# Two-layer trunk mixing linear, sparse and latent attention, with an MLP

A Trainium2 kernel in raw Bass, and a series of changes to it. Each change is traced through the code, then its result is given.

The kernel runs two layers over 512 tokens, each with input projections, three kinds of attention, an output projection and a squared-ReLU MLP, while the activations `x` stay in SBUF. Weights arrive as 96 units per layer through two `raw` slots loaded by the sync engine; the scalar engine's `split` writes a high part into `wh`, the vector engine's `low_part` writes the remainder into `wl`, and the tensor engine multiplies with both. Eight PSUM banks are reused in the order of `USES`, each with one semaphore for fills and one for reads. Every other hand-over between engines, and most hand-overs within one engine, goes through a counting semaphore whose wait value is computed by `Sem.at` or written as a literal. A layer index multiplied by the semaphore's increments per layer keeps the counts aligned across both layers.

## The inputs

The reference program's inputs, by name, type and shape:

~~~text
x: float32 [1, 512, 1024]
attn_norm: float32 [2, 1024]
w_in: float32 [2, 1024, 2968]
gla_gate_up: float32 [2, 16, 256]
gla_gate_bias: float32 [2, 256]
gla_out_norm: float32 [2, 4, 128]
dsa_q_norm: float32 [2, 64]
dsa_k_norm: float32 [2, 64]
dsa_out_norm: float32 [2, 4, 64]
mla_q_latent_norm: float32 [2, 192]
mla_kv_latent_norm: float32 [2, 128]
mla_w_uq: float32 [2, 192, 384]
mla_w_ukv: float32 [2, 128, 512]
mla_q_norm: float32 [2, 96]
mla_k_norm: float32 [2, 96]
mla_out_norm: float32 [2, 4, 64]
w_out: float32 [2, 1024, 1024]
mlp_norm: float32 [2, 1024]
w_up: float32 [2, 1024, 4096]
w_down: float32 [2, 4096, 1024]
~~~

## The kernel

This version passes the check below. Parts that the changes do not touch are left out, as marked.

~~~python
from contextlib import ExitStack
import numpy as np
import concourse.bass as bass
from concourse import mybir
F32 = mybir.dt.float32
F32R = mybir.dt.float32r
ALU = mybir.AluOpType
ACT = mybir.ActivationFunctionType
P = 128
T = 512
D = 1024
KB = D // P
TB = T // P
DEPTH = 2
D_FF = 4096
EPS = 1e-6
NEG = -1e30
TAKEN = -3e38
GLA_H, GLA_DK, GLA_DV, RANK, TAU, CHUNK = 4, 64, 128, 16, 16.0, 64
H, DH = 4, 64
IDX_H, IDX_D = 8, 32
TOPK = min(256, T // 4)
SEL_AT = {1: 0, 2: 2 * P, 3: 5 * P, 4: 9 * P}
Q_RANK, KV_RANK, NOPE, ROPE = 192, 128, 64, 32
QK = NOPE + ROPE
NCHUNK = T // CHUNK
_WIDTHS = [256, 256, 512, 512, RANK, 256, 256, 256, IDX_H * IDX_D, IDX_D, IDX_H, Q_RANK, KV_RANK, ROPE]
_C = np.concatenate([[0], np.cumsum(_WIDTHS)]).tolist()
GQ, GK, GV, GG, GLR, DQ, DK, DV, IQ, IK, IW, CQ, CKV, KR, D_IN = _C
UNITS = ["iq0", "iq1", "small", "dv", "dv", "dv", "cq", "ckv", "dq0", "dq1", "dk0", "dk1",
         "gq0", "gq1", "gk0", "gk1", "gg0", "gg1", "gg2", "gg3", "gv", "gv", "gv", "gv"]
N_IN = len(UNITS)
N_OUT = KB
GROUPS = D_FF // (8 * P)
N_MLP = GROUPS * 16
N_UNIT = N_IN + N_OUT + N_MLP
AHEAD = 2
DVW = H * DH + IDX_H + RANK
DV_BLOCKS = [(0, 3), (3, 6), (6, 8)]
G_ATTN, G_MLP, G_BIAS, G_GLA, G_DQ, G_DK, G_DSA, G_QLAT, G_KVLAT, G_MQ, G_MK, G_MLA = (
    0, 8, 16, 18, 22, 23, 24, 26, 28, 29, 30, 31)
W_GATE = 33
W_UQ = W_GATE + 256
W_UKV = W_UQ + 2 * H * QK
N_PAR = W_UKV + H * (NOPE + DH)
C_ID = 0
C_BLK = C_ID + P
C_ROT = C_BLK + P
C_EPS = C_ROT + ROPE
C_GM = C_EPS + 1
C_CAUSAL = C_GM + CHUNK
C_SCAN = C_CAUSAL + T
C_COS = C_SCAN + T
C_SIN = C_COS + T
N_CONST = C_SIN + T
class Sem:
    def __init__(self, ctx, nc, name, per, start=0):
        self.sem = ctx.enter_context(nc.semaphore(name))
        self.per, self.start = per, start
    def at(self, layer, k):
        return self.sem, layer * self.per + (self.start + k + 1)
USES = (
    [("iq0", 0), ("xstat", 6), ("iq1", 1), ("rcol", 7), ("small", 0),
     ("dv0", 4), ("dv1", 5), ("dv2", 6), ("dv3", 7), ("cq", 1), ("glr", 6)]
    + [(f"rel{i}", 2 + i % 2) for i in range(3 * IDX_H)]
    + [("ckv", 0), ("gz0", 4), ("gz1", 5), ("dq0", 1), ("cqst", 6), ("ckvst", 7)]
    + [("dq1", 0), ("dqst0", 2), ("mq0", 4), ("dk0", 1), ("mqst0", 6), ("mrot0", 7)]
# ... lines 68 to 83 left out
NO_FILL = ("mo0", "mo1", "do0", "do1")
class Banks:
    def __init__(self, ctx, nc):
        self.place, self.per, self.fills = {}, [0] * 8, [0] * 8
        for name, b in USES:
            self.place[name] = (b, self.per[b], self.fills[b])
            self.per[b] += 1
            self.fills[b] += name not in NO_FILL
        self.t = [ctx.enter_context(nc.psum_tensor(f"bank{b}", [P, T], F32)) for b in range(8)]
        self.fill = [ctx.enter_context(nc.semaphore(f"bank{b}_filled")) for b in range(8)]
        self.free = [ctx.enter_context(nc.semaphore(f"bank{b}_freed")) for b in range(8)]
    def __getitem__(self, name):
        return self.t[self.place[name][0]]
    def filled(self, l, name):
        b, _, k = self.place[name]
        return self.fill[b], l * self.fills[b] + (k + 1)
    def vacant(self, l, name):
        b, k, _ = self.place[name]
        return self.free[b], l * self.per[b] + k
    def freed(self, l, name):
        b, k, _ = self.place[name]
        return self.free[b], l * self.per[b] + (k + 1)
    def on_fill(self, name):
        return self.fill[self.place[name][0]], 1
    def on_read(self, name):
        return self.free[self.place[name][0]], 1
NORMS = (["cqst", "ckvst", "dqst0", "mqst0", "dqst1", "mqst1", "dkst0", "mqst2", "dkst1", "mqst3"]
         + [f"mkst{h}" for h in range(H)] + [f"gst{h}" for h in range(GLA_H)]
         + ["most0", "most1", "dost0", "dost1"])
N_NORM = len(NORMS)
VEC_LINKS = 400
ACT_LINKS = 2
def build_trunk(nc, x_in, stream, params, consts, out):
    with ExitStack() as ctx:
        base = nc.sbuf_base if isinstance(nc.sbuf_base, int) else nc.sbuf_base()
        slab = ctx.enter_context(nc.sbuf_tensor("slab", [P, 207 * 256], F32))
# ... lines 120 to 122 left out
        def place(name, shape, dt=F32, at=None):
            words = int(np.prod(shape[1:]))
            off = cursor[0] if at is None else at
            if at is None:
                cursor[0] += (4 * words + 31) // 32 * 32
                assert cursor[0] <= base + 207 * 1024, (name, cursor[0] - base)
            t = nc.alloc_sbuf_tensor_at(name, list(shape), dt, offset=off)
            return t, off
        x, _ = place("x", [P, KB, T])
        xgh, _ = place("xgh", [P, KB, T], F32R)
# ... lines 133 to 172 left out
        rcol, _ = place("rcol", [P, TB])
        iws, _ = place("iws", [P, 3, IDX_H])
        m8, _ = place("m8", [P, 3, 8])
        mx, _ = place("mx", [P, 2, H * TB])
# ... lines 177 to 184 left out
        def causal(qb):
            return con[:, C_CAUSAL + (TB - 1 - qb) * P:C_CAUSAL + T]
        def gain(c, lo=0, hi=P):
            return par[lo:hi, c:c + 1]
        B = Banks(ctx, nc)
        def S(name, per=1, start=0):
            return Sem(ctx, nc, name, per, start)
        x_loaded = ctx.enter_context(nc.semaphore("x_loaded"))
        const_loaded = ctx.enter_context(nc.semaphore("const_loaded"))
        par_loaded = ctx.enter_context(nc.semaphore("par_loaded"))
        raw_loaded = [ctx.enter_context(nc.semaphore(f"raw_loaded{i}")) for i in range(2)]
        out_stored = ctx.enter_context(nc.semaphore("out_stored"))
        hi_ready = S("hi_ready", N_UNIT)
        lo_ready = S("lo_ready", N_UNIT, start=1)
        token_spent = S("token_spent", 5)
        x_ready = S("x_ready", 8 * GROUPS, start=8)
        xh_ready = S("xh_ready", 2 * KB)
        xl_ready = S("xl_ready", 2 * KB)
        sq_ready = S("sq_ready", 2 * KB)
        sq_summed = S("sq_summed", 2 * KB)
        rb_ready = S("rb_ready", 2)
        ones_ready = S("ones_ready", 0)
        zeroed = S("zeroed", 5)
        ik_ready = S("ik_ready", 4)
        kr_ready = S("kr_ready")
        rel_used = S("rel_used", 3 * IDX_H)
        gate_ready = S("gate_ready", 2)
        decay_ready = S("decay_ready", 2)
        exp_ready = S("exp_ready", 2)
        nsq_ready = S("nsq_ready", N_NORM)
        nrs_ready = S("nrs_ready", N_NORM)
        nrs_used = S("nrs_used", N_NORM, start=1)
        krsq_ready = S("krsq_ready")
        krg_ready = S("krg_ready")
        qg_ready = S("qg_ready", H)
        kend_ready = S("kend_ready", 2)
        gexp_ready = S("gexp_ready", GLA_H)
        gg_ready = S("gg_ready", GLA_H)
        lg_ready = S("lg_ready", 2 * H * TB)
        p_ready = S("p_ready", 2 * H * TB)
        pn_ready = S("pn_ready", 2 * H * TB)
        weighed = S("weighed", 2 * H * TB, start=1)
        mixf_ready = S("mixf_ready", KB)
        mixh_ready = S("mixh_ready", KB)
        mix_ready = S("mix_ready", KB)
        up_filled = [S(f"up_filled{b}", GROUPS * 4) for b in range(2)]
        up_freed = [S(f"up_freed{b}", GROUPS * 4) for b in range(2)]
        dn_filled = [S(f"down_filled{b}", GROUPS * 4) for b in range(2)]
        dn_freed = [S(f"down_freed{b}", GROUPS * 4) for b in range(2)]
        hh_ready = S("hh_ready", GROUPS * 8)
        hid_ready = S("hid_ready", GROUPS * 8)
        hl_ready = S("hl_ready", GROUPS * 8, start=1)
        vec_chain = S("vec_chain", VEC_LINKS)
        act_chain = S("act_chain", ACT_LINKS)
        block = ctx.enter_context(nc.Block())
        def unit_done(l, u):
            if u >= N_IN:
                return B.filled(l, f"out{u - N_IN}")
            if UNITS[u] == "dv":
                return B.filled(l, "dv3") if u == 5 else token_spent.at(l, u - 3)
            if UNITS[u] == "gv":
                return B.filled(l, "gv3") if u == 23 else token_spent.at(l, u - 20 + 2)
            return B.filled(l, UNITS[u])
        passed = ctx.enter_context(nc.semaphore("passed"))
        def alone(eng):
            eng.sem_inc(passed, 1)
        def norm_index(name):
            return NORMS.index(name)
        REL = [(qb, h) for qb in (3, 2, 1) for h in range(IDX_H)]
        def scores_of(qb):
            return sel[:, SEL_AT[qb]:SEL_AT[qb + 1]]
        @block.sync
        def _(sp):
            sp.dma_start(x[:], x_in).then_inc(x_loaded, 16)
            with sp.Fori(0, (DEPTH * N_UNIT + AHEAD) // 2) as i:
                for s in range(2):
                    sp.wait_ge(lo_ready.sem, 2 * i + s)
                    sp.dma_start(raw[:, s], stream[2 * i + s]).then_inc(raw_loaded[s], 16)
            for d in range(KB):
                sp.wait_ge(*x_ready.at(DEPTH, d - KB))
                sp.dma_start(out[:, d], x[:, d]).then_inc(out_stored, 16)
            sp.wait_ge(out_stored, 16 * KB)
        @block.gpsimd
        def _(pool):
            pool.memset(ones[:], 1.0).then_inc(ones_ready.sem, 1)
            def sum_squares(l, half):
                for k in range(KB):
                    e = half * KB + k
                    pool.wait_ge(*sq_ready.at(l, e))
                    if k == 0:
                        alone(pool)
                        op = pool.tensor_copy(lnb[:], sqb[:, k % 2])
                    else:
                        pool.wait_ge(*sq_summed.at(l, e - 1))
                        op = pool.tensor_tensor(lnb[:], lnb[:], sqb[:, k % 2], ALU.add)
                    op.then_inc(sq_summed.sem, 1)
            with pool.Fori(0, DEPTH) as l:
                pool.wait_ge(*xl_ready.at(l, -1))
                pool.dma_start(par[:], params[l]).then_inc(par_loaded, 16)
                sum_squares(l, 0)
                pool.wait_ge(*x_ready.at(l, -1))
                alone(pool)
                pool.memset(ikp[:], 0.0).then_inc(zeroed.sem, 1)
                pool.memset(dqp[:], 0.0).then_inc(zeroed.sem, 1)
                pool.memset(gqp[:], 0.0).then_inc(zeroed.sem, 1)
                pool.wait_ge(*B.filled(l, "rel23"))
                alone(pool)
                pool.memset(sct[:], 0.0).then_inc(zeroed.sem, 1)
                pool.wait_ge(*B.filled(l, "mv1"))
                alone(pool)
                pool.memset(ke[:], 0.0).then_inc(zeroed.sem, 1)
                sum_squares(l, 1)
                with pool.Fori(0, GROUPS) as g:
                    for d in range(KB):
                        pool.wait_ge(dn_freed[d % 2].sem, l * 16 + g * 4 + (d // 2 + 1))
                        pool.tensor_tensor(x[:, d], x[:, d], rsb[:, d % 2], ALU.add).then_inc(x_ready.sem, 1)
        @block.tensor
        def _(pe):
            def weights_ready(l, u):
                pe.wait_ge(*lo_ready.at(l, u))
            def n_block(k):
                return slice(k * P, (k + 1) * P)
            def feature_unit(l, u, name, act_h, act_l, order=range(KB), before=None):
                s = u % 2
                weights_ready(l, u)
                pe.wait_ge(*B.vacant(l, name))
                bank = B[name]
# ... lines 312 to 345 left out
            def stat(l, name, lhsT, rhs, rows=P):
                pe.wait_ge(*nsq_ready.at(l, norm_index(name)))
                pe.wait_ge(*B.vacant(l, name))
                pe.matmul(B[name][0:rows, :], lhsT, rhs, start=True, stop=True).then_inc(*B.on_fill(name))
            def sq_of(name):
                return sqb[:, norm_index(name) % 2]
            pe.wait_ge(const_loaded, 16)
            pe.wait_ge(*ones_ready.at(0, 0))
            with pe.Fori(0, DEPTH) as l:
                def x_part(k):
                    pe.wait_ge(*xl_ready.at(l, k))
                def unit(u, before=None):
                    feature_unit(l, u, UNITS[u], xgh, xgl, before=before)
                def total(name, half):
                    pe.wait_ge(*sq_summed.at(l, half * KB + KB - 1))
                    pe.wait_ge(*B.vacant(l, name))
                    pe.matmul(B[name][:], ones[:], lnb[:], start=True, stop=True).then_inc(*B.on_fill(name))
                def mla_q(h):
                    name = f"mq{h}"
                    pe.wait_ge(*nrs_used.at(l, 0))
                    pe.wait_ge(*B.vacant(l, name))
                    c = W_UQ + h * QK
                    pe.matmul(B[name][0:QK], par[:, c:c + QK], cqn[:, 0], start=True, stop=False)
                    c += H * QK
                    pe.matmul(B[name][0:QK], par[0:64, c:c + QK], cqn[0:64, 1], start=False, stop=True)\
                        .then_inc(*B.on_fill(name))
                def mla_q_rest(h):
                    stat(l, f"mqst{h}", ones[0:QK, 0:QK], sq_of(f"mqst{h}")[0:QK], QK)
                    pe.wait_ge(*qg_ready.at(l, h))
                    pe.wait_ge(*B.vacant(l, f"mrot{h}"))
                    alone(pe)
                    pe.matmul(B[f"mrot{h}"][64:QK], con[64:QK, C_ROT:C_ROT + ROPE], tf[64:QK, h % 2],
                              start=True, stop=True).then_inc(*B.on_fill(f"mrot{h}"))
                def mla_k(h):
                    name = f"mk{h}"
                    pe.wait_ge(*nrs_used.at(l, 1))
                    pe.wait_ge(*B.vacant(l, name))
                    c = W_UKV + h * (NOPE + DH)
                    pe.matmul(B[name][0:NOPE], par[:, c:c + NOPE], ckvn[:], start=True, stop=True)\
                        .then_inc(*B.on_fill(name))
                def mla_k_stat(h):
                    name = f"mkst{h}"
                    pe.wait_ge(*nsq_ready.at(l, norm_index(name)))
                    pe.wait_ge(*krsq_ready.at(l, 0))
                    pe.wait_ge(*B.vacant(l, name))
                    pe.matmul(B[name][0:QK], ones[0:NOPE, 0:QK], sq_of(name)[0:NOPE], start=True, stop=False)
                    pe.matmul(B[name][0:QK], ones[64:QK, 0:QK], cqn[64:QK, 1], start=False, stop=True)\
                        .then_inc(*B.on_fill(name))
                def mla_v(i):
                    name = f"mv{i}"
                    pe.wait_ge(*B.vacant(l, name))
                    vcols = par[:, W_UKV:N_PAR].rearrange("p (h c) -> p h c", h=H)[:, :, NOPE:NOPE + DH]
                    for j in range(2):
                        tb = 2 * i + j
                        m = pe.matmul(B[name][:, j * 256:(j + 1) * 256], ckvn[:, tb * P:(tb + 1) * P], vcols,
                                      start=True, stop=True)
                    m.then_inc(*B.on_fill(name))
# ... lines 403 to 501 left out
                def gla_scores(h):
                    pe.wait_ge(*B.vacant(l, f"gs{h}"))
                    for tb in range(TB):
                        tk = slice(tb * P, (tb + 1) * P)
                        m = pe.matmul(B[f"gs{h}"][:, tk], kinv[:, h // 2, tk], gqp[:, h, tk], start=True, stop=True)
                    m.then_inc(*B.on_fill(f"gs{h}"))
# ... lines 508 to 532 left out
                def attend(a):
                    base_i = 0 if a == "m" else H * TB
                    def logits(i):
                        h, qb = divmod(i, TB)
                        name = f"{a}lg{i}"
                        n = (qb + 1) * P
                        pe.wait_ge(*B.vacant(l, name))
                        if a == "m":
                            lhs, rhs = qT[0:QK, h, qb * P:(qb + 1) * P], kT[0:QK, h, 0:n]
                        else:
                            lhs, rhs = dqp[:, h, qb * P:(qb + 1) * P], dkn[:, h // 2, 0:n]
                        pe.matmul(B[name][:, 0:n], lhs, rhs, start=True, stop=True).then_inc(*B.on_fill(name))
                    def turn(i):
                        h, qb = divmod(i, TB)
                        name = f"{a}pt{i}"
                        pe.wait_ge(*B.vacant(l, name))
                        pe.wait_ge(*pn_ready.at(l, base_i + i))
                        for kb in range(qb + 1):
                            m = pe.transpose(B[name][:, kb * P:(kb + 1) * P],
                                             pb[:, i % 2, kb * P:(kb + 1) * P], ident)
                        m.then_inc(*B.on_fill(name))
                    def weigh(i):
# ... lines 555 to 561 left out
                        for kb in range(qb + 1):
                            m = pe.matmul(B[name][hp * 64:(hp + 1) * 64, qb * P:(qb + 1) * P],
                                          v[:, kb, h * DH:(h + 1) * DH], ptb[:, i % 2, kb * P:(kb + 1) * P],
                                          start=(kb == 0), stop=(kb == qb))
                        m.then_inc(weighed.sem, 1)
                    logits(0)
                    for i in range(H * TB):
# ... lines 569 to 576 left out
                    stat(l, f"{a}ost1", blk, sq_of(f"{a}ost1"))
                pe.wait_ge(*nrs_used.at(l, norm_index("mkst3")))
                pe.wait_ge(*B.freed(l, "mv1"))
                attend("m")
                pe.wait_ge(*nrs_used.at(l, norm_index("dkst1")))
                attend("d")
                mixed = [0, 1, 2, 3, 6, 7, 4, 5]
                def mix_part(k):
                    pe.wait_ge(*mix_ready.at(l, mixed.index(k)))
                for d in range(KB):
                    feature_unit(l, N_IN + d, f"out{d}", xgh, xgl, order=mixed,
                                 before=mix_part if d == 0 else None)
                def mlp_unit(s, waits, src_h, src_l, filled, before=None):
                    for w in waits:
                        pe.wait_ge(*w)
                    for k in range(KB):
                        if before is not None:
                            before(k)
                        pe.matmul(B.t[s][:], wl[:, s, n_block(k)], src_h[:, k], start=(k == 0), stop=False)
                        pe.matmul(B.t[s][:], wh[:, s, n_block(k)], src_h[:, k], start=False, stop=False)
                        m = pe.matmul(B.t[s][:], wh[:, s, n_block(k)], src_l[:, k], start=False, stop=(k == KB - 1))
                    m.then_inc(filled.sem, 1)
                pe.wait_ge(*xl_ready.at(l, 2 * KB - 1))
                total("mstat", 1)
                alone(pe)
                with pe.Fori(0, GROUPS) as g:
                    with pe.Fori(0, 4) as p:
                        for s in range(2):
                            mlp_unit(s, [(lo_ready.sem, l * N_UNIT + g * 16 + p * 2 + (N_IN + N_OUT + s + 2)),
                                         (up_freed[s].sem, l * 16 + g * 4 + p),
                                         (dn_freed[s].sem, l * 16 + g * 4)],
                                     xmh, xml, up_filled[s])
                    pe.wait_ge(hl_ready.sem, l * 32 + g * 8 + 9)
                    alone(pe)
                    with pe.Fori(0, 4) as p:
                        for s in range(2):
                            mlp_unit(s, [(lo_ready.sem, l * N_UNIT + g * 16 + p * 2 + (N_IN + N_OUT + 8 + s + 2)),
                                         (up_freed[s].sem, l * 16 + g * 4 + 4),
                                         (dn_freed[s].sem, l * 16 + g * 4 + p)],
                                     hh, hl, dn_filled[s])
        @block.scalar
        def _(act):
            act.dma_start(con[:], consts).then_inc(const_loaded, 16)
            act.wait_ge(const_loaded, 16)
            act.wait_ge(*ones_ready.at(0, 0))
            def split(s, loads):
                act.wait_ge(raw_loaded[s], 16 * loads)
                act.activation(wh[:, s], raw[:, s], ACT.Copy).then_inc(hi_ready.sem, 1)
            split(0, 1)
            split(1, 1)
            with act.Fori(0, DEPTH) as l:
                links = [0]
                def link(ins):
                    links[0] += 1
                    ins.then_inc(act_chain.sem, 1)
                    act.wait_ge(*act_chain.at(l, links[0] - 1))
                def next_unit(u):
                    act.wait_ge(*unit_done(l, u))
                    split(u % 2, l * (N_UNIT // 2) + ((u + AHEAD) // 2 + 1))
                def gained(k, e, dst, g):
                    act.activation(dst[:, k], x[:, k], ACT.Copy, scale=gain(g + k)).then_inc(xh_ready.sem, 1)
                    if e >= 2:
                        act.wait_ge(*sq_summed.at(l, e - 2))
                    act.activation(sqb[:, k % 2], x[:, k], ACT.Square).then_inc(sq_ready.sem, 1)
                def square(name, src, rows=slice(0, P), wait=None):
                    if wait is not None:
                        act.wait_ge(*wait)
                    act.activation(sqb[rows, norm_index(name) % 2], src, ACT.Square).then_inc(nsq_ready.sem, 1)
                def factor(name, n, rows=P):
                    i = norm_index(name)
                    act.wait_ge(*B.filled(l, name))
                    act.wait_ge(*nrs_ready.at(l, i - 1))
                    act.activation(lnb[0:rows], B[name][0:rows, :], ACT.Ln, scale=1.0 / n, bias=eps[0:rows])\
                        .then_inc(*B.on_read(name))
                    act.wait_ge(*B.freed(l, name))
                    act.wait_ge(*nrs_used.at(l, i - 2))
                    act.activation(rsb[0:rows, i % 2], lnb[0:rows], ACT.Exp, scale=-0.5).then_inc(nrs_ready.sem, 1)
                act.wait_ge(par_loaded, 16 * l + 16)
                for k in range(KB):
                    act.wait_ge(*x_ready.at(l, k - KB))
                    gained(k, k, xgh, G_ATTN)
                def tasks(u):
# ... lines 659 to 671 left out
                    if u == 6:
                        act.wait_ge(*B.filled(l, "glr"))
                        act.activation(glrs[:], B["glr"][0:RANK, :], ACT.Copy).then_inc(*B.on_read("glr"))
                        for i, (qb, h) in enumerate(REL):
                            n = (qb + 1) * P
                            act.wait_ge(*B.filled(l, f"rel{i}"))
                            if i >= 2:
                                act.wait_ge(*rel_used.at(l, i - 2))
                            act.activation(sqb[:, i % 2, 0:n], B[f"rel{i}"][:, 0:n], ACT.Relu)\
                                .then_inc(*B.on_read(f"rel{i}"))
                    if u == 7:
                        for pr in range(2):
                            act.wait_ge(*B.filled(l, f"gz{pr}"))
                            bias = gain(G_BIAS + pr)
                            act.activation(tf[:, pr], B[f"gz{pr}"][:], ACT.Identity, bias=bias)
                            act.activation(e2[:, pr], B[f"gz{pr}"][:], ACT.Abs, bias=bias)\
                                .then_inc(*B.on_read(f"gz{pr}"))
                            act.wait_ge(*B.freed(l, f"gz{pr}"))
                            link(act.activation(e2[:, pr], e2[:, pr], ACT.Exp, scale=-1.0))
                            act.activation(e2[:, pr], e2[:, pr], ACT.Ln, bias=ones[:, 0:1])\
                                .then_inc(gate_ready.sem, 1)
                        act.wait_ge(*rel_used.at(l, 3 * IDX_H - 1))
                        act.wait_ge(*B.freed(l, "cq"))
                        act.activation(lnb[0:64], cqn[0:64, 1], ACT.Square)
                        square("cqst", cqn[:, 0])
                        square("ckvst", ckvn[:], wait=B.freed(l, "ckv"))
                    if u == 8:
                        for pr in range(2):
                            act.wait_ge(*decay_ready.at(l, pr))
                            act.activation(e1[:, pr], tf[:, pr], ACT.Exp, scale=1.0 / TAU)
                            act.activation(e2[:, pr], tf[:, pr], ACT.Exp, scale=-1.0 / TAU)\
                                .then_inc(exp_ready.sem, 1)
                        factor("cqst", Q_RANK)
                        factor("ckvst", KV_RANK)
# ... lines 706 to 737 left out
                    if 16 <= u <= 19:
                        h = u - 16
                        act.wait_ge(*B.freed(l, f"gg{h}"))
                        if h == 0:
                            act.wait_ge(*nrs_used.at(l, norm_index("dqst1")))
                        if h >= 2:
                            act.wait_ge(*gg_ready.at(l, h - 2))
                        act.activation(pb[:, h % 2], gg[:, h], ACT.Exp, scale=-1.0).then_inc(gexp_ready.sem, 1)
                for u in range(N_IN):
                    next_unit(u)
                    tasks(u)
                def mix_high(j, k):
                    act.wait_ge(*mixf_ready.at(l, j))
                    act.activation(xgh[:, k], tf[:, j % 2], ACT.Copy).then_inc(mixh_ready.sem, 1)
# ... lines 752 to 758 left out
                def attend(a):
                    base_i = 0 if a == "m" else H * TB
                    scale = (QK if a == "m" else DH) ** -0.5
                    def exponentials(i):
                        qb = i % TB
                        n = (qb + 1) * P
                        act.wait_ge(*lg_ready.at(l, base_i + i))
                        ai = 0 if a == "m" else 1
                        act.activation(pb[:, i % 2, 0:n], pb[:, i % 2, 0:n], ACT.Exp, scale=scale,
                                       bias=nb[:, ai, i:i + 1], accum_out=rsum[:, ai, i:i + 1])\
                            .then_inc(p_ready.sem, 1)
                    def turned(i):
                        n = (i % TB + 1) * P
                        act.wait_ge(*B.filled(l, f"{a}pt{i}"))
                        act.wait_ge(*weighed.at(l, base_i + i - 2))
                        act.activation(ptb[:, i % 2, 0:n], B[f"{a}pt{i}"][:, 0:n], ACT.Copy)\
                            .then_inc(*B.on_read(f"{a}pt{i}"))
                    def out_square(p):
                        square(f"{a}ost{p}", B[f"{a}o{p}"][:], wait=weighed.at(l, base_i + 8 * p + 7))
                    def out_mix(p):
                        factor(f"{a}ost{p}", DH)
                        mix_high((4 if a == "m" else 6) + p, (6 if a == "m" else 4) + p)
# ... lines 781 to 790 left out
                    out_mix(1)
                attend("m")
                attend("d")
                for d in range(KB):
                    next_unit(N_IN + d)
                    act.wait_ge(*B.freed(l, f"out{d}"))
                    gained(d, KB + d, xmh, G_MLP)
                with act.Fori(0, GROUPS) as g:
                    with act.Fori(0, 4) as p:
                        for s in range(2):
                            act.wait_ge(up_filled[s].sem, l * 16 + g * 4 + p + 1)
                            split(s, l * 48 + g * 8 + p + 18)
                            act.wait_ge(hl_ready.sem, l * 32 + g * 8 + p * 2 + s)
                            act.activation(tf[:, s], B.t[s][:], ACT.Relu).then_inc(up_freed[s].sem, 1)
                            act.wait_ge(up_freed[s].sem, l * 16 + g * 4 + p + 1)
                            act.activation(hh[:, p * 2 + s], tf[:, s], ACT.Square).then_inc(hh_ready.sem, 1)
                    with act.Fori(0, 4) as p:
                        for s in range(2):
                            act.wait_ge(dn_filled[s].sem, l * 16 + g * 4 + p + 1)
                            split(s, l * 48 + g * 8 + p + 22)
        @block.vector
        def _(vec):
            vec.sem_inc(lo_ready.sem, 1)
            vec.sem_inc(nrs_used.sem, 1)
            vec.sem_inc(weighed.sem, 1)
            vec.sem_inc(hl_ready.sem, 1)
            vec.wait_ge(const_loaded, 16)
            def low_part(s, hi_wait):
                vec.wait_ge(*hi_wait)
                vec.tensor_tensor(wl[:, s], raw[:, s], wh[:, s], ALU.subtract).then_inc(lo_ready.sem, 1)
            low_part(0, hi_ready.at(0, 0))
            low_part(1, hi_ready.at(0, 1))
            vec.wait_ge(x_loaded, 16)
            vec.sem_inc(x_ready.sem, 8)
            with vec.Fori(0, DEPTH) as l:
                links = [0]
                def link(ins):
                    links[0] += 1
                    ins.then_inc(vec_chain.sem, 1)
                    vec.wait_ge(*vec_chain.at(l, links[0] - 1))
                def after(ins, sem, value):
                    ins.then_inc(sem, 1)
                    vec.wait_ge(sem, value)
                def gained_low(k, e, dst_h, dst_l, g):
                    vec.wait_ge(*xh_ready.at(l, e))
                    vec.scalar_tensor_tensor(dst_l[:, k], x[:, k], gain(g + k), dst_h[:, k],
                                             ALU.mult, ALU.subtract).then_inc(xl_ready.sem, 1)
                def evacuate(name, dst, rows=slice(0, P), factor=None):
                    vec.wait_ge(*B.filled(l, name))
                    f = rb[rows] if factor is None else factor
                    vec.tensor_tensor(dst, B[name][rows, :], f, ALU.mult).then_inc(*B.on_read(name))
                def select_step(i):
                    qb = 3 - i % 3
                    top = m8[:, qb - 1]
                    alone(vec)
                    link(vec.max(top, scores_of(qb)))
                    alone(vec)
                    link(vec.match_replace(scores_of(qb), top, scores_of(qb), TAKEN))
                def use_factor(name):
                    vec.wait_ge(*nrs_ready.at(l, norm_index(name)))
                    return rsb[:, norm_index(name) % 2]
                vec.wait_ge(par_loaded, 16 * l + 16)
                for k in range(KB):
                    gained_low(k, k, xgh, xgl, G_ATTN)
                vec.wait_ge(*rb_ready.at(l, 0))
                def dsa_queries(pr):
                    f = use_factor(f"dqst{pr}")
                    if pr == 0:
                        vec.wait_ge(*zeroed.at(l, 1))
                    for hp in range(2):
                        r = slice(64 * hp, 64 * hp + 64)
                        op = vec.scalar_tensor_tensor(dqp[r, 2 * pr + hp], dqr[r, pr], gain(G_DQ, r.start, r.stop),
                                                      f[r], ALU.mult, ALU.mult)
                    op.then_inc(nrs_used.sem, 1)
                def dsa_keys(pr):
                    f = use_factor(f"dkst{pr}")
                    vec.scalar_tensor_tensor(dkn[:, pr], dkn[:, pr], gain(G_DK), f, ALU.mult, ALU.mult)\
                        .then_inc(nrs_used.sem, 1)
                def mla_gain(h):
                    if h == 0:
                        vec.wait_ge(*exp_ready.at(l, 1))
                    vec.wait_ge(*nsq_ready.at(l, norm_index(f"mqst{h}")))
                    vec.tensor_scalar(tf[0:QK, h % 2], B[f"mq{h}"][0:QK, :], gain(G_MQ, 0, QK), None, ALU.mult)\
                        .then_inc(*B.on_read(f"mq{h}"))
                    vec.wait_ge(*B.freed(l, f"mq{h}"))
                    vec.tensor_tensor(qT[64:QK, h], tf[64:QK, h % 2], cos, ALU.mult).then_inc(qg_ready.sem, 1)
                def mla_queries(h):
                    vec.wait_ge(*B.filled(l, f"mrot{h}"))
                    vec.wait_ge(*qg_ready.at(l, h))
                    after(vec.tensor_tensor(tf[64:QK, h % 2], B[f"mrot{h}"][64:QK, :], sin, ALU.mult),
                          B.on_read(f"mrot{h}")[0], B.freed(l, f"mrot{h}")[1])
                    link(vec.tensor_tensor(tf[64:QK, h % 2], tf[64:QK, h % 2], qT[64:QK, h], ALU.add))
                    f = use_factor(f"mqst{h}")
                    after(vec.tensor_tensor(qT[0:QK, h], tf[0:QK, h % 2], f[0:QK], ALU.mult),
                          nrs_used.sem, nrs_used.at(l, norm_index(f"mqst{h}"))[1])
                def mla_keys(h):
                    f = use_factor(f"mkst{h}")
                    vec.scalar_tensor_tensor(kT[0:NOPE, h], B[f"mk{h}"][0:NOPE, :], gain(G_MK, 0, NOPE), f[0:NOPE],
                                             ALU.mult, ALU.mult).then_inc(*B.on_read(f"mk{h}"))
                    vec.tensor_tensor(kT[64:QK, h], kT[64:QK, 3], f[64:QK], ALU.mult).then_inc(nrs_used.sem, 1)
                def silu(h):
                    vec.wait_ge(*gexp_ready.at(l, h))
                    link(vec.tensor_scalar(pb[:, h % 2], pb[:, h % 2], 1.0, None, ALU.add))
                    link(vec.reciprocal(pb[:, h % 2], pb[:, h % 2]))
                    vec.tensor_tensor(gg[:, h], gg[:, h], pb[:, h % 2], ALU.mult).then_inc(gg_ready.sem, 1)
                def tasks(u):
# ... lines 897 to 918 left out
                    if u == 5:
# ... lines 920 to 925 left out
                        vec.wait_ge(*B.freed(l, "dv3"))
                        link(vec.tensor_scalar(iws[:], dvt[:, 1:4, H * DH:H * DH + IDX_H],
                                               float(IDX_H * IDX_D) ** -0.5, None, ALU.mult))
                    if u == 6:
                        evacuate("cq", cqn[:, 0])
                        for i, (qb, h) in enumerate(REL):
# ... lines 932 to 934 left out
                            after(vec.scalar_tensor_tensor(dst, sqb[:, i % 2, 0:n], iws[:, qb - 1, h:h + 1],
                                                           causal(qb) if h == 0 else dst, ALU.mult, ALU.add),
                                  rel_used.sem, rel_used.at(l, i)[1])
                    if u == 7:
                        evacuate("ckv", ckvn[:])
# ... lines 940 to 947 left out
                    if u == 8:
                        f = use_factor("cqst")
                        vec.scalar_tensor_tensor(cqn[:, 0], cqn[:, 0], gain(G_QLAT), f, ALU.mult, ALU.mult)
                        vec.scalar_tensor_tensor(cqn[0:64, 1], cqn[0:64, 1], gain(G_QLAT + 1, 0, 64), f[0:64],
                                                 ALU.mult, ALU.mult).then_inc(nrs_used.sem, 1)
                        f = use_factor("ckvst")
                        vec.scalar_tensor_tensor(ckvn[:], ckvn[:], gain(G_KVLAT), f, ALU.mult, ALU.mult)\
                            .then_inc(nrs_used.sem, 1)
                    if u == 9:
                        mla_gain(0)
# ... lines 958 to 1022 left out
                done = 0
                for u in range(N_IN):
                    low_part(u % 2, hi_ready.at(l, u + AHEAD))
                    tasks(u)
# ... lines 1027 to 1052 left out
                def masked_scores(h):
                    vec.wait_ge(*B.filled(l, f"gs{h}"))
                    if h >= 2:
                        vec.wait_ge(*B.filled(l, f"go{h - 2}"))
                    src = B[f"gs{h}"][:].rearrange("p (t c) -> p t c", t=TB)
                    for hp in range(2):
                        r = slice(64 * hp, 64 * hp + 64)
                        m = con[r, C_GM:C_GM + CHUNK].unsqueeze(1).to_broadcast([64, TB, CHUNK])
                        op = vec.tensor_tensor(sct[r, h % 2, :, r], src[r, :, r], m, ALU.mult)
                    op.then_inc(*B.on_read(f"gs{h}"))
                def mix(j, k, name, bank, freed, g, gate=None):
# ... lines 1064 to 1067 left out
                    if gate is None:
                        vec.sem_inc(mixf_ready.sem, 1)
                    else:
                        vec.tensor_tensor(tf[:, j % 2], tf[:, j % 2], gg[:, gate], ALU.mult)\
                            .then_inc(mixf_ready.sem, 1)
                    vec.sem_inc(nrs_used.sem, 1)
                    vec.wait_ge(*mixh_ready.at(l, j))
                    vec.tensor_tensor(xgl[:, k], tf[:, j % 2], xgh[:, k], ALU.subtract).then_inc(mix_ready.sem, 1)
# ... lines 1076 to 1098 left out
                    def normalise(i):
                        n = (i % TB + 1) * P
                        vec.wait_ge(*p_ready.at(l, base_i + i))
                        link(vec.reciprocal(rinv[:, ai, i:i + 1], rsum[:, ai, i:i + 1]))
                        vec.tensor_scalar(pb[:, i % 2, 0:n], pb[:, i % 2, 0:n], rinv[:, ai, i:i + 1], None, ALU.mult)\
                            .then_inc(pn_ready.sem, 1)
                    def out_mix(p):
                        mix((4 if a == "m" else 6) + p, (6 if a == "m" else 4) + p, f"{a}ost{p}", f"{a}o{p}",
                            None, (G_MLA if a == "m" else G_DSA) + p)
# ... lines 1108 to 1117 left out
                for d in range(KB):
                    low_part(d % 2, hi_ready.at(l, N_IN + d + AHEAD))
                    vec.wait_ge(*B.filled(l, f"out{d}"))
                    vec.tensor_tensor(x[:, d], x[:, d], B[f"out{d}"][:], ALU.add).then_inc(*B.on_read(f"out{d}"))
# ... lines 1122 to 1127 left out
                alone(vec)
                with vec.Fori(0, GROUPS) as g:
                    with vec.Fori(0, 4) as p:
                        for s in range(2):
                            low_part(s, (hi_ready.sem, l * N_UNIT + g * 16 + p * 2 + (N_IN + N_OUT + AHEAD + 1 + s)))
                            vec.wait_ge(hh_ready.sem, l * 32 + g * 8 + p * 2 + (s + 1))
                            vec.tensor_tensor(sqb[:, s], tf[:, s], tf[:, s], ALU.mult).then_inc(hid_ready.sem, 1)
                            vec.wait_ge(hid_ready.sem, l * 32 + g * 8 + p * 2 + (s + 1))
                            vec.tensor_tensor(hl[:, p * 2 + s], sqb[:, s], hh[:, p * 2 + s], ALU.subtract)\
                                .then_inc(hl_ready.sem, 1)
                    with vec.Fori(0, 4) as p:
                        for s in range(2):
                            low_part(s, (hi_ready.sem, l * N_UNIT + g * 16 + p * 2 + (N_IN + N_OUT + 8 + AHEAD + 1 + s)))
                            vec.wait_ge(dn_filled[s].sem, l * 16 + g * 4 + p + 1)
                            vec.wait_ge(x_ready.sem, l * 32 + g * 8 + p * 2 + (7 + s))
                            vec.tensor_tensor(rsb[:, s], B.t[s][:], rb[:], ALU.mult).then_inc(dn_freed[s].sem, 1)
                assert links[0] <= VEC_LINKS
                vec.sem_inc(vec_chain.sem, VEC_LINKS - links[0])
def weight_stream(w_in, w_out, w_up, w_down):
    cols = {"iq": IQ, "dq": DQ, "dk": DK, "gq": GQ, "gk": GK, "gg": GG}
    def blocks(w, rows, columns):
        part = w[rows[0]:rows[1]][:, columns]
        return part.reshape(-1, P, part.shape[1]).transpose(1, 0, 2).reshape(P, -1)
    stream = np.zeros((DEPTH * N_UNIT + AHEAD, P, 1024), w_in.dtype)
    for l in range(DEPTH):
        n = l * N_UNIT
        token = 0
        for u, name in enumerate(UNITS):
# ... lines 1156 to 1162 left out
            elif name == "dv":
                a, b = DV_BLOCKS[u - 3]
                rows, c = (a * P, b * P), np.r_[DV:DV + H * DH, IW:IW + IDX_H, GLR:GLR + RANK]
            elif name == "gv":
                rows, c = (2 * (u - 20) * P, 2 * (u - 19) * P), np.r_[GV:GV + GLA_H * GLA_DV]
# ... lines 1168 to 1223 left out
def kernel(**inputs):
# ... lines 1225 to 1234 left out
    args = [nc.dram_tensor(n, v.shape, F32, kind="ExternalInput").ap() for n, v in arrays.items()]
    out = nc.dram_tensor("out_y", (P, KB, T), F32, kind="ExternalOutput").ap()
# ... lines 1237 to 1241 left out
~~~

## The check

Each version is built for the chip and then run in the instruction-level simulator with its race detector on. The run must end, and the outputs must be finite and agree with the reference within bounds. A version can fail by a data race (a PSUM bank conflict among them), a semaphore race, a deadlock, NaN or inf, wrong values, a read of memory that it has not written, or a refusal by the build. The simulator fills memory that was never written with NaN and refuses most reads of bytes that still belong to an earlier tile.

## Change 1, to the kernel above

~~~diff
--- before.py
+++ after.py
@@ -99,10 +99,10 @@
         return self.fill[b], l * self.fills[b] + (k + 1)
     def vacant(self, l, name):
         b, k, _ = self.place[name]
-        return self.free[b], l * self.per[b] + k
+        return self.free[b], l * self.per[b] + (k + 1)
     def freed(self, l, name):
         b, k, _ = self.place[name]
-        return self.free[b], l * self.per[b] + (k + 1)
+        return self.free[b], l * self.per[b] + (k + 2)
     def on_fill(self, name):
         return self.fill[self.place[name][0]], 1
     def on_read(self, name):
@@ -199,7 +199,7 @@
         token_spent = S("token_spent", 5)
         x_ready = S("x_ready", 8 * GROUPS, start=8)
         xh_ready = S("xh_ready", 2 * KB)
-        xl_ready = S("xl_ready", 2 * KB)
+        xl_ready = S("xl_ready", 2 * KB, start=1)
         sq_ready = S("sq_ready", 2 * KB)
         sq_summed = S("sq_summed", 2 * KB)
         rb_ready = S("rb_ready", 2)
@@ -212,8 +212,8 @@
         decay_ready = S("decay_ready", 2)
         exp_ready = S("exp_ready", 2)
         nsq_ready = S("nsq_ready", N_NORM)
-        nrs_ready = S("nrs_ready", N_NORM)
-        nrs_used = S("nrs_used", N_NORM, start=1)
+        nrs_ready = S("nrs_ready", N_NORM, start=1)
+        nrs_used = S("nrs_used", N_NORM, start=2)
         krsq_ready = S("krsq_ready")
         krg_ready = S("krg_ready")
         qg_ready = S("qg_ready", H)
@@ -223,17 +223,17 @@
         lg_ready = S("lg_ready", 2 * H * TB)
         p_ready = S("p_ready", 2 * H * TB)
         pn_ready = S("pn_ready", 2 * H * TB)
-        weighed = S("weighed", 2 * H * TB, start=1)
+        weighed = S("weighed", 2 * H * TB, start=2)
         mixf_ready = S("mixf_ready", KB)
         mixh_ready = S("mixh_ready", KB)
         mix_ready = S("mix_ready", KB)
         up_filled = [S(f"up_filled{b}", GROUPS * 4) for b in range(2)]
-        up_freed = [S(f"up_freed{b}", GROUPS * 4) for b in range(2)]
+        up_freed = [S(f"up_freed{b}", GROUPS * 4, start=1) for b in range(2)]
         dn_filled = [S(f"down_filled{b}", GROUPS * 4) for b in range(2)]
-        dn_freed = [S(f"down_freed{b}", GROUPS * 4) for b in range(2)]
+        dn_freed = [S(f"down_freed{b}", GROUPS * 4, start=1) for b in range(2)]
         hh_ready = S("hh_ready", GROUPS * 8)
         hid_ready = S("hid_ready", GROUPS * 8)
-        hl_ready = S("hl_ready", GROUPS * 8, start=1)
+        hl_ready = S("hl_ready", GROUPS * 8, start=2)
         vec_chain = S("vec_chain", VEC_LINKS)
         act_chain = S("act_chain", ACT_LINKS)
         block = ctx.enter_context(nc.Block())
@@ -258,7 +258,7 @@
             sp.dma_start(x[:], x_in).then_inc(x_loaded, 16)
             with sp.Fori(0, (DEPTH * N_UNIT + AHEAD) // 2) as i:
                 for s in range(2):
-                    sp.wait_ge(lo_ready.sem, 2 * i + s)
+                    sp.wait_ge(lo_ready.sem, 2 * i + (s + 1))
                     sp.dma_start(raw[:, s], stream[2 * i + s]).then_inc(raw_loaded[s], 16)
             for d in range(KB):
                 sp.wait_ge(*x_ready.at(DEPTH, d - KB))
@@ -296,7 +296,7 @@
                 sum_squares(l, 1)
                 with pool.Fori(0, GROUPS) as g:
                     for d in range(KB):
-                        pool.wait_ge(dn_freed[d % 2].sem, l * 16 + g * 4 + (d // 2 + 1))
+                        pool.wait_ge(dn_freed[d % 2].sem, l * 16 + g * 4 + (d // 2 + 2))
                         pool.tensor_tensor(x[:, d], x[:, d], rsb[:, d % 2], ALU.add).then_inc(x_ready.sem, 1)
         @block.tensor
         def _(pe):
@@ -602,17 +602,17 @@
                 with pe.Fori(0, GROUPS) as g:
                     with pe.Fori(0, 4) as p:
                         for s in range(2):
-                            mlp_unit(s, [(lo_ready.sem, l * N_UNIT + g * 16 + p * 2 + (N_IN + N_OUT + s + 2)),
-                                         (up_freed[s].sem, l * 16 + g * 4 + p),
-                                         (dn_freed[s].sem, l * 16 + g * 4)],
+                            mlp_unit(s, [(lo_ready.sem, l * N_UNIT + g * 16 + p * 2 + (N_IN + N_OUT + s + 3)),
+                                         (up_freed[s].sem, l * 16 + g * 4 + p + 1),
+                                         (dn_freed[s].sem, l * 16 + g * 4 + 1)],
                                      xmh, xml, up_filled[s])
-                    pe.wait_ge(hl_ready.sem, l * 32 + g * 8 + 9)
+                    pe.wait_ge(hl_ready.sem, l * 32 + g * 8 + 10)
                     alone(pe)
                     with pe.Fori(0, 4) as p:
                         for s in range(2):
-                            mlp_unit(s, [(lo_ready.sem, l * N_UNIT + g * 16 + p * 2 + (N_IN + N_OUT + 8 + s + 2)),
-                                         (up_freed[s].sem, l * 16 + g * 4 + 4),
-                                         (dn_freed[s].sem, l * 16 + g * 4 + p)],
+                            mlp_unit(s, [(lo_ready.sem, l * N_UNIT + g * 16 + p * 2 + (N_IN + N_OUT + 8 + s + 3)),
+                                         (up_freed[s].sem, l * 16 + g * 4 + 5),
+                                         (dn_freed[s].sem, l * 16 + g * 4 + p + 1)],
                                      hh, hl, dn_filled[s])
         @block.scalar
         def _(act):
@@ -800,9 +800,9 @@
                         for s in range(2):
                             act.wait_ge(up_filled[s].sem, l * 16 + g * 4 + p + 1)
                             split(s, l * 48 + g * 8 + p + 18)
-                            act.wait_ge(hl_ready.sem, l * 32 + g * 8 + p * 2 + s)
+                            act.wait_ge(hl_ready.sem, l * 32 + g * 8 + p * 2 + (s + 1))
                             act.activation(tf[:, s], B.t[s][:], ACT.Relu).then_inc(up_freed[s].sem, 1)
-                            act.wait_ge(up_freed[s].sem, l * 16 + g * 4 + p + 1)
+                            act.wait_ge(up_freed[s].sem, l * 16 + g * 4 + p + 2)
                             act.activation(hh[:, p * 2 + s], tf[:, s], ACT.Square).then_inc(hh_ready.sem, 1)
                     with act.Fori(0, 4) as p:
                         for s in range(2):
@@ -810,10 +810,10 @@
                             split(s, l * 48 + g * 8 + p + 22)
         @block.vector
         def _(vec):
-            vec.sem_inc(lo_ready.sem, 1)
-            vec.sem_inc(nrs_used.sem, 1)
-            vec.sem_inc(weighed.sem, 1)
-            vec.sem_inc(hl_ready.sem, 1)
+            for sem in (lo_ready, xl_ready, nrs_ready, nrs_used, weighed, hl_ready, *up_freed, *dn_freed):
+                vec.sem_inc(sem.sem, sem.start)
+            for freed in B.free:
+                vec.sem_inc(freed, 1)
             vec.wait_ge(const_loaded, 16)
             def low_part(s, hi_wait):
                 vec.wait_ge(*hi_wait)
~~~

The change gives many semaphores and every bank's `free` semaphore one more initial count, issued by a loop on the vector engine, and raises the matching wait values by one. Two things are to be checked: whether the literal waits on `lo_ready`, whose `start` stays 1, can all be met and still protect `raw` and `wl`, and whether each added count matches every wait on its semaphore.

`lo_ready` begins at 1 and gains one per `low_part`. For stream unit U, `2 * i + (s + 1)` is U + 1, so units 0 to U-1 have had `low_part`. Slot `raw[:, s]` last held U-2, whose `split` precedes its `low_part` through `hi_ready`. Unit U-1 sits in the other slot, and its load was issued earlier. In `mlp_unit`, unit n now waits for n + 3 plus 96 per layer, which is `low_part` n+1. That needs `split` n+1, which follows the fill of unit n-1, an earlier matmul group. `wl[:, s]` is rewritten only after `split` n+2, which follows the fill of unit n.

The startup loop issues `sem.start`, and `at` adds the same `start`. Each bank gets 1, so `vacant` at k + 1 is 1 plus k reads, and `freed` at k + 2 includes the named read. Literals agree: `hl_ready` at 10 is 2 plus eight blocks, `up_freed` at 5 is 1 plus four, and the pool's `d // 2 + 2` is 1 plus `d // 2 + 1` products. Each of these waits stands for the event that it stood for before.

Verdict: it passes the check.

Result: the version passed the check.

## Change 2, on top of change 1

~~~diff
--- before.py
+++ after.py
@@ -195,7 +195,7 @@
         raw_loaded = [ctx.enter_context(nc.semaphore(f"raw_loaded{i}")) for i in range(2)]
         out_stored = ctx.enter_context(nc.semaphore("out_stored"))
         hi_ready = S("hi_ready", N_UNIT)
-        lo_ready = S("lo_ready", N_UNIT, start=1)
+        lo_ready = S("lo_ready", N_UNIT, start=2)
         token_spent = S("token_spent", 5)
         x_ready = S("x_ready", 8 * GROUPS, start=8)
         xh_ready = S("xh_ready", 2 * KB)
@@ -622,6 +622,7 @@
             def split(s, loads):
                 act.wait_ge(raw_loaded[s], 16 * loads)
                 act.activation(wh[:, s], raw[:, s], ACT.Copy).then_inc(hi_ready.sem, 1)
+            act.preload_act_table_set("natural_log_exp_and_others")
             split(0, 1)
             split(1, 1)
             with act.Fori(0, DEPTH) as l:
~~~

The change raises the `start` of `lo_ready` from 1 to 2 and adds a preload of the `natural_log_exp_and_others` table set before the first `split`. Two things are to be checked: whether the initial count of `lo_ready` agrees with its `at` waits and its literal waits, and whether each activation function runs with a table set that holds it.

The startup loop runs `vec.sem_inc(sem.sem, sem.start)` over a list that names `lo_ready`, so its initial count is now 2. After `low_part` of unit u in layer l the count is 2 + 96l + u + 1, and `lo_ready.at(l, u)` is 96l + u + 3, the same number. The sync engine waits for U + 1 before loading unit U: 2 plus U - 1 calls, so units 0 to U-2, the last being the previous holder of `raw[:, s]`. Units 0 and 1 wait for 1 and 2, both present at the start. The literals for MLP unit n come to 96l + n + 3, that unit's own `low_part`.

The printed scalar code uses `Copy`, `Square`, `Ln`, `Exp`, `Relu`, `Identity` and `Abs`. The Trainium skill, "ScalarE: Activation LUTs", states that the named set holds both exp and ln, and that a pass of the compiler back end puts a load before every activation that needs one. The preload touches no buffer and no semaphore, so each function finds its table and no order changes.

Verdict: it passes the check.

Result: the version passed the check.

## Change 3, on top of change 2

~~~diff
--- before.py
+++ after.py
@@ -99,10 +99,10 @@
         return self.fill[b], l * self.fills[b] + (k + 1)
     def vacant(self, l, name):
         b, k, _ = self.place[name]
-        return self.free[b], l * self.per[b] + (k + 1)
+        return self.free[b], l * self.per[b] + k
     def freed(self, l, name):
         b, k, _ = self.place[name]
-        return self.free[b], l * self.per[b] + (k + 2)
+        return self.free[b], l * self.per[b] + (k + 1)
     def on_fill(self, name):
         return self.fill[self.place[name][0]], 1
     def on_read(self, name):
@@ -622,7 +622,6 @@
             def split(s, loads):
                 act.wait_ge(raw_loaded[s], 16 * loads)
                 act.activation(wh[:, s], raw[:, s], ACT.Copy).then_inc(hi_ready.sem, 1)
-            act.preload_act_table_set("natural_log_exp_and_others")
             split(0, 1)
             split(1, 1)
             with act.Fori(0, DEPTH) as l:
~~~

The change lowers the wait values of `vacant` and `freed` by one and removes the activation table preload, leaving the initial increment of every bank's `free` semaphore in place. Two things are to be checked: whether a `vacant` wait holds the tensor engine until the bank's previous contents have been read, and whether a `freed` wait passes only after the named read has completed.

The startup loop `for freed in B.free:` still adds 1, so a bank's semaphore reads one plus the reads done. `vacant` now returns k, which k - 1 reads meet. Bank 0 holds `iq0` and then `small`; the wait for `small` is 1, supplied at startup, so an unread `iq0` does not hold the tensor engine. That fault cannot act first: `small` is unit 2, and its `low_part` stands in the vector loop, behind `vec.wait_ge(*rb_ready.at(l, 0))`.

`freed` now returns k + 1, which k reads and the startup count meet without the named read. Bank 6 holds `xstat` first, at k 0, so `B.freed(0, "xstat")` is 1 before any read. The `xstat` statistic becomes a factor in the form printed in `factor`: `Ln` out of the bank with `on_read`, a wait on `B.freed`, then `Exp` of the `Ln` output. For `xstat` the factor is `rb`, announced by `rb_ready`. The wait on bank 6 passes while `Ln` is still writing its output, and `Exp` reads that output with nothing ordering it behind that write.

Verdict: it fails with a data race.

Result: the version failed with a data race.

~~~text
RaceCondition: Single-core race (core 0)
READ(rb_86) without proper synchronization with prior op WRITE(rb_86) which is Activation instruction #21, but this READ is only synchronized with Activation instructions through #19.
Prior Instruction I-2617 : ACT Activation wait:S[bank6_filled]>=R[Activation_tmp_2614] out=[dt.float32@rb_86_set:[[512, 128], [1, 512]]] in=[dt.float32@bank6_set:[[512, 128], [1, 512]], dt.float32@con_88_set+288:[[2401, 128], [1, 1]], 0.0009765625, 0] func=ActivationFunctionType.Ln  update:S[bank6_freed]++1
Current Instruction I-2619 : ACT Activation wait:S[bank6_freed]>=R[Activation_tmp_2614] out=[dt.float32@rb_86_set:[[512, 128], [1, 512]]] in=[dt.float32@rb_86_set:[[512, 128], [1, 512]], 0, -0.5, 0] func=ActivationFunctionType.Exp  update:S[rb_ready]++1
~~~

## Change 4, on top of change 2

~~~diff
--- before.py
+++ after.py
@@ -223,7 +223,7 @@
         lg_ready = S("lg_ready", 2 * H * TB)
         p_ready = S("p_ready", 2 * H * TB)
         pn_ready = S("pn_ready", 2 * H * TB)
-        weighed = S("weighed", 2 * H * TB, start=2)
+        weighed = S("weighed", 2 * H * TB, start=1)
         mixf_ready = S("mixf_ready", KB)
         mixh_ready = S("mixh_ready", KB)
         mix_ready = S("mix_ready", KB)
@@ -622,7 +622,6 @@
             def split(s, loads):
                 act.wait_ge(raw_loaded[s], 16 * loads)
                 act.activation(wh[:, s], raw[:, s], ACT.Copy).then_inc(hi_ready.sem, 1)
-            act.preload_act_table_set("natural_log_exp_and_others")
             split(0, 1)
             split(1, 1)
             with act.Fori(0, DEPTH) as l:
~~~

The change lowers the `start` of `weighed` from 2 to 1 and removes the activation table preload. Two things are to be checked: whether the initial increment of `weighed` agrees with every wait on it, so that `ptb` is rewritten and `out_square` reads only after the matmuls concerned, and whether every activation function still runs with a table set that holds it.

The startup loop runs `vec.sem_inc(sem.sem, sem.start)` and its list names `weighed`, so the initial count falls to 1 together with the `start` that `at` adds. Each `weigh` adds one on its last matmul, 32 per layer. Before writing `ptb[:, i % 2, 0:n]`, `turned(i)` waits for `weighed.at(l, base_i + i - 2)`, which is 32l + base_i + i. Less the initial 1, that is the calls up to i-2, the previous reader of the slot. In layer 0 the first two values are 0 and 1, both met at startup. `out_square(p)` waits for `weighed.at(l, base_i + 8 * p + 7)`, or 32l + base_i + 8p + 9: 1 plus every call through the last of heads 2p and 2p+1. Its square therefore reads a finished bank.

Scalar functions such as `Exp`, `Ln`, `Relu` and `Square` receive their tables from loads placed before each activation needing one. The removed preload had no operand in `raw`, `wh` or any bank and signalled no semaphore, so only an early choice of set disappears.

Verdict: it passes the check.

Result: the version passed the check.

## Change 5, to the kernel above

~~~diff
--- before.py
+++ after.py
@@ -596,7 +596,9 @@
                         pe.matmul(B.t[s][:], wh[:, s, n_block(k)], src_h[:, k], start=False, stop=False)
                         m = pe.matmul(B.t[s][:], wh[:, s, n_block(k)], src_l[:, k], start=False, stop=(k == KB - 1))
                     m.then_inc(filled.sem, 1)
-                pe.wait_ge(*xl_ready.at(l, 2 * KB - 1))
+                for k in range(KB):
+                    pe.wait_ge(*xh_ready.at(l, KB + k))
+                    pe.wait_ge(*xl_ready.at(l, KB + k))
                 total("mstat", 1)
                 alone(pe)
                 with pe.Fori(0, GROUPS) as g:
@@ -690,7 +692,7 @@
                             link(act.activation(e2[:, pr], e2[:, pr], ACT.Exp, scale=-1.0))
                             act.activation(e2[:, pr], e2[:, pr], ACT.Ln, bias=ones[:, 0:1])\
                                 .then_inc(gate_ready.sem, 1)
-                        act.wait_ge(*rel_used.at(l, 3 * IDX_H - 1))
+                        act.wait_ge(*rel_used.at(l, 2 * IDX_H - 1))
                         act.wait_ge(*B.freed(l, "cq"))
                         act.activation(lnb[0:64], cqn[0:64, 1], ACT.Square)
                         square("cqst", cqn[:, 0])
~~~

The change replaces one `xl_ready` wait before `total("mstat", 1)` with per-block waits on `xh_ready` and `xl_ready`, and lowers the `rel_used` index awaited before the `cqst` squares. Two things are to be checked: whether the `xh_ready` and `xl_ready` waits cover all of `xmh` and `xml`, and whether the vector engine has finished reading `sqb` before `cqst` and `ckvst` overwrite it.

The scalar engine's `gained(d, KB + d, xmh, G_MLP)` writes block d of `xmh` and adds to `xh_ready`. `gained_low` waits for that count, writes the low block and adds to `xl_ready`. With 16 increments a layer, the new loop's waits run from 16l + 9 to 16l + 16 on both, and its last `xl_ready` value is the one that the old wait used. All eight blocks are covered, and none needs a later matmul.

In `REL`, entry i is read by the vector engine from `sqb[:, i % 2, 0:n]`, which then adds to `rel_used`. The new wait asks for 24l + 16. The scalar engine already waited for 24l + 22 before writing entry 23, through `rel_used.at(l, i - 2)`, so the new wait adds nothing: entries 22 and 23 may still be unread. `B.freed(l, "cq")` does not help, because `evacuate("cq", cqn[:, 0])` stands before the `REL` loop. `cqst` has norm index 0, so `square("cqst", cqn[:, 0])` overwrites `sqb[:, 0]`, the slot of entry 22, while the vector engine may still be reading it. `ckvst` is protected: its `B.freed(l, "ckv")` follows the loop.

Verdict: it fails with a data race.

Result: the version failed with a data race.

~~~text
RaceCondition: Single-core race (core 0)
WRITE(sqb_82) without proper synchronization with prior op READ(sqb_82) which is DVE instruction #54, but this WRITE is only synchronized with DVE instructions through #53.
Prior Instruction I-4087 : DVE TensorScalarPtr wait:S[bank2_freed]>=R[DVE_tmp_4084] out=[dt.float32@sel_76_set:[[1152, 128], [1, 256]]] in=[dt.float32@sqb_82_set:[[1024, 128], [1, 256]], dt.float32@iws_92_set+6:[[24, 128], [1, 1]], dt.float32@sel_76_set:[[1152, 128], [1, 256]]] op0=AluOpType.mult reverse0=False op1=AluOpType.add reverse1=False apply_transpose=False is_tensor_scalar_addr=False is_scalar_tensor_tensor=True is_tensor_tensor_scan=False negate_second_output=False  update:S[rel_used]++1
[cut]
~~~

## Change 6, to the kernel above

~~~diff
--- before.py
+++ after.py
@@ -258,7 +258,7 @@
             sp.dma_start(x[:], x_in).then_inc(x_loaded, 16)
             with sp.Fori(0, (DEPTH * N_UNIT + AHEAD) // 2) as i:
                 for s in range(2):
-                    sp.wait_ge(lo_ready.sem, 2 * i + s)
+                    sp.wait_ge(lo_ready.sem, 2 * i + (s + 1))
                     sp.dma_start(raw[:, s], stream[2 * i + s]).then_inc(raw_loaded[s], 16)
             for d in range(KB):
                 sp.wait_ge(*x_ready.at(DEPTH, d - KB))
~~~

The change raises by one the `lo_ready` value for which the sync engine waits before each load into `raw`. Two things are to be checked: whether every such wait can be met without the awaited `low_part` depending on the load being held back, and whether each load into `raw[:, s]` follows the last `split` and `low_part` reads of that slot.

`lo_ready` starts with `vec.sem_inc(lo_ready.sem, 1)` and gains one per `low_part`. For unit U = 2i + s the new value is U + 1, so `low_part` calls 0 to U-1. Unit 0 needs only the initial 1. In general `low_part` U-1 waits for `split` U-1, which waits for load U-1 into the other slot, issued earlier. Load U feeds `split` U and `low_part` U, which stand behind those of U-1 on their engines. Where both ends are printed, vector tasks wait for scalar work of the same or an earlier unit, as `use_factor("cqst")` and `factor("cqst", Q_RANK)` do at `u == 8`. The final load, unit 193, waits for 194, and the 194 `low_part` calls bring the count to 195.

Slot `raw[:, s]` last held unit U-2. Its `split` read ends before `hi_ready` rises, its `low_part` waits for that, and `lo_ready` rises when the `low_part` completes. The count U + 1 includes U-2 and one unit more, so both reads of the slot precede the load.

Verdict: it passes the check.

Result: the version passed the check.
